# A change to a kernel

A Trainium2 kernel in Tile for eight cores. Each change is traced through the code before it is run; then its result is given, and at the end why.

## The inputs

From the reference program:

~~~python
D_MODEL = 1024
BATCH = 1
SEQ = 4096
DEPTH = 1
N_META = 16
N_Q_HEADS = 8
N_KV_HEADS = 2
HEAD_DIM = 64
Q_GROUP = N_Q_HEADS // N_KV_HEADS
ATTN_DIM = N_Q_HEADS * HEAD_DIM
KV_DIM = N_KV_HEADS * HEAD_DIM
WINDOW = 128
BLK = 128
PAD = BLK - N_META
N_BUCKETS = 32
MAX_DISTANCE = 128
CONV_CH = D_MODEL // 2
CONV_W = 3
IN_PROJ = ATTN_DIM + 2 * KV_DIM + 3 * CONV_CH
MIX_DIM = ATTN_DIM + CONV_CH
SPLITS = (ATTN_DIM, ATTN_DIM + KV_DIM, ATTN_DIM + 2 * KV_DIM,
          ATTN_DIM + 2 * KV_DIM + CONV_CH, ATTN_DIM + 2 * KV_DIM + 2 * CONV_CH)
N_GROUPS = 4
EXPERTS_PER_GROUP = 8
N_EXPERTS = N_GROUPS * EXPERTS_PER_GROUP
TOP_K = 2
D_EXPERT = D_MODEL // 2
MOE_BLK = 128
EPS = 1e-6
NEG_INF = -1e30
kernel_name = 'hymba_swa_sink_shortconv_hier_moe'
_drawn_inputs = setup_float32
def setup_float32(seed: int = 0) -> dict:
    key = jax.random.key(0)
    ks = jax.random.split(key, 20)
    f32 = jnp.float32
    def nrm(k, shape, scale):
        return jax.random.normal(k, shape, f32) * scale
    def gain(k, shape):
        return 1.0 + 0.02 * jax.random.normal(k, shape, f32)
    return {
        'x': nrm(ks[0], (BATCH, SEQ, D_MODEL), 1.0),
        'meta_tokens': nrm(ks[1], (N_META, D_MODEL), 1.0),
        'rel_bias': nrm(ks[2], (N_BUCKETS, N_Q_HEADS), 0.2),
        'mix_norm_g': gain(ks[3], (DEPTH, D_MODEL)),
        'w_in': nrm(ks[4], (DEPTH, D_MODEL, IN_PROJ), D_MODEL ** -0.5),
        'q_norm_g': gain(ks[5], (DEPTH, HEAD_DIM)),
        'k_norm_g': gain(ks[6], (DEPTH, HEAD_DIM)),
        'attn_sinks': nrm(ks[7], (DEPTH, N_Q_HEADS), 0.5),
        'conv_w': nrm(ks[8], (DEPTH, CONV_W, CONV_CH), CONV_W ** -0.5),
        'attn_out_norm_g': gain(ks[9], (DEPTH, ATTN_DIM)),
        'conv_out_norm_g': gain(ks[10], (DEPTH, CONV_CH)),
        'w_out': nrm(ks[11], (DEPTH, MIX_DIM, D_MODEL), MIX_DIM ** -0.5),
        'ffn_norm_g': gain(ks[12], (DEPTH, D_MODEL)),
        'w_group_router': nrm(ks[13], (DEPTH, D_MODEL, N_GROUPS), D_MODEL ** -0.5),
        'b_group_router': nrm(ks[14], (DEPTH, N_GROUPS), 0.01),
        'w_expert_router': nrm(ks[15], (DEPTH, D_MODEL, N_GROUPS, EXPERTS_PER_GROUP), D_MODEL ** -0.5),
        'b_expert_router': nrm(ks[16], (DEPTH, N_GROUPS, EXPERTS_PER_GROUP), 0.01),
        'w_gate': nrm(ks[17], (DEPTH, N_EXPERTS, D_MODEL, D_EXPERT), D_MODEL ** -0.5),
        'w_up': nrm(ks[18], (DEPTH, N_EXPERTS, D_MODEL, D_EXPERT), D_MODEL ** -0.5),
        'w_down': nrm(ks[19], (DEPTH, N_EXPERTS, D_EXPERT, D_MODEL), D_EXPERT ** -0.5),
    }
def setup_float32(seed=0):
    import zlib
    import numpy as np
    out = dict(_drawn_inputs(seed))
    spreads = {}
    factors = {'q_norm_g': 2.948,
     'k_norm_g': 2.941,
     'attn_sinks': 64.0,
     'attn_out_norm_g': 11.251,
     'conv_out_norm_g': 10.965,
     'b_group_router': 25.205,
     'b_expert_router': 21.337,
     'ffn_norm_g': 6.099}
    for name, (base, spread) in spreads.items():
        noise = np.random.default_rng([zlib.crc32(name.encode()), seed]).standard_normal(out[name].shape)
        drawn = base * np.exp(spread * noise) if base else spread * noise
        out[name] = __import__('jax').numpy.asarray(drawn.astype(out[name].dtype))
    for name, factor in factors.items():
        out[name] = (out[name] * factor).astype(out[name].dtype)
    return out
def setup_inputs():
    return {k: jnp.asarray(v).astype(jnp.bfloat16) for k, v in setup_float32(0).items()}
~~~

## The kernel

This version passes the check below. Parts that the changes do not touch are left out, as marked.

~~~python
import math
import ml_dtypes
import numpy as np
import concourse.bass as bass
from concourse import mybir
from concourse.libnrt import PhysicalAddress, get_dma_mask_from_physical, logical_to_physical_core_id
from concourse.kernels.custom_comms.mesh import tile_mesh_allgather_device, tile_mesh_alltoall_device
RG = [list(range(8))]
BF = mybir.dt.bfloat16
F32 = mybir.dt.float32
F16 = mybir.dt.float16
FR = mybir.dt.float32r
I32 = mybir.dt.int32
U32 = mybir.dt.uint32
AF = mybir.ActivationFunctionType
OP = mybir.AluOpType
AX = mybir.AxisListType
CAP = 128
NX = 256
KB = 1024
EPS = 1e-6
def input_shard_spec():
    return {}
def _bucket_table():
    n = np.arange(256)
    nf = np.maximum(n, 1).astype(np.float32)
    large = 16 + (np.log(nf / np.float32(16)) / math.log(128 / 16) * 16).astype(np.int32)
    b = np.where(n < 16, n, np.minimum(large, 31))
    oh = np.zeros((32, 384), np.float32)
    neg = np.full((8, 384), -1e30, np.float32)
    for j in range(128, 256):
        oh[b[255 - j], j] = 1.0
        neg[:, j] = 0.0
    return oh, neg
# ... lines 35 to 43 left out
    orders = [sorted(specs, key=key) for key in keys]
# ... lines 45 to 65 left out
class Mem:
    def __init__(self, pool, limit, table):
        self.pool, self.table = pool, table
        size = {}
        for n, (shape, dtype, t0, t1, bufs) in table.items():
            per = -(-int(np.prod(shape[1:])) * mybir.dt.size(dtype) // 128) * 128
            size[n] = (per * bufs, t0, t1)
        self.offs = _place(size, limit)
        self.size = size
    def __call__(self, name):
        shape, dtype, t0, t1, bufs = self.table[name]
        off, per = self.offs[name], self.size[name][0] // bufs
        if bufs == 1:
            return self.pool.tile(list(shape), dtype, name=name, offset=off)
        return [self.pool.tile(list(shape), dtype, name=f"{name}_{i}", offset=off + i * per) for i in range(bufs)]
def kernel(tc, ins, outs):
# ... lines 82 to 84 left out
    pid = nc.partition_id()
# ... lines 86 to 93 left out
    cf_np = np.concatenate([eye, bd, np.tile(rowc, (128, 1)), np.arange(256, dtype=np.float32)[None].repeat(128, 0)], 1)
# ... lines 95 to 109 left out
    toep_d = nc.dram_tensor("toep", [8, 384], BF)
    NS = 8 * CAP
    send_d = [nc.dram_tensor("send_d", [NS, 1024], BF)] * 2
    recv_d = [nc.dram_tensor(f"recv_d{p}", [NS, 1024], BF) for p in range(2)]
    yrecv_d = [nc.dram_tensor(f"yrecv_d{p}", [NS, 1024], BF) for p in range(2)]
    gath_d = [nc.dram_tensor(f"gath_d{p}", [7, 128, 2, 1024], BF) for p in range(2)]
    with tc.sbuf_pool(name="cst", bufs=1) as cst, tc.sbuf_pool(name="small", bufs=2) as sm, \
            tc.sbuf_pool(name="big", bufs=1) as bigp, tc.psum_pool(name="ps", bufs=1) as ps:
        table = {
            "xt": ([128, 5, 1024], BF, 0, 5, 1),
            "wkb": ([128, 8, 128], BF, 0, 1, 1),
            "wqr": ([128, 8, 512], FR, 0, 1, 1),
            "wkr": ([128, 8, 256], FR, 0, 1, 1),
            "wr_": ([128, 8, 1664], BF, 0, 4, 1),
            "gb": ([128, 1024], BF, 0, 0.5, 1),
            "zt": ([128, 1024], BF, 0, 1.4, 1),
            "wrt": ([128, 8, 36], BF, 0, 1.6, 1),
            "mr": ([1, 512], BF, 0, 2, 1),
            "toe": ([8, 384], BF, 0, 1, 1),
            "ohs": ([32, 384], BF, 0, 1, 1),
            "negs": ([8, 384], F32, 0, 1, 1),
            "kz": ([128, 2, 2, 640], FR, 0, 4.3, 1),
            "vz": ([128, 5, 2, 192], F16, 0, 4.3, 1),
            "bias": ([128, 8, 256], BF, 0, 4.3, 1),
            "hnr": ([128, 8, 640], FR, 0, 1, 1),
            "hnh": ([128, 8, 640], F16, 0, 4, 1),
            "hn": ([128, 1024], F32, 0, 0.5, 2),
            "qT": ([128, 4, 512], FR, 0.9, 4.3, 1),
            "sq": ([128, 512], FR, 0.9, 1, 2),
            "rs": ([128, 512], F32, 0.9, 1, 2),
            "cT0": ([128, 4, 256], FR, 1.5, 3, 1),
            "cT1": ([128, 4, 256], FR, 3.5, 5, 1),
            "csq": ([128, 4, 256], BF, 1.5, 4, 1),
# ... lines 143 to 146 left out
            "aT0": ([128, 4, 256], FR, 1.5, 3, 1),
            "aT1": ([128, 4, 256], FR, 3.5, 5, 1),
            "asq": ([128, 4, 256], BF, 1.5, 4.3, 1),
            "p_": ([128, 4, 256], F16, 1.5, 4.3, 2),
            "pn": ([128, 4, 256], F16, 1.5, 4.3, 2),
            "pts": ([128, 2, 2, 2, 128], F16, 1.5, 4.3, 2),
            "ht0": ([128, 2, 1024], F32, 3, 10, 1),
            "ht1": ([128, 2, 1024], F32, 5, 10, 1),
            "hx0": ([128, 2, 1024], BF, 3, 3.5, 1),
            "hx1": ([128, 2, 1024], BF, 5, 5.5, 1),
            "hTr": ([128, 8, 128], F32, 3, 5, 2),
            "XT": ([128, 8, NX], BF, 5.6, 8, 4),
            "xg": ([128, 1024], BF, 4.1, 8, 8),
            "act": ([128, 4, NX], BF, 5.6, 8, 2),
# ... lines 161 to 163 left out
            "mine0": ([128, 2, 1024], BF, 6.6, 10, 1),
            "mine1": ([128, 2, 1024], BF, 8.5, 10, 1),
        }
        for el, (tg, tu, td) in enumerate(((1.6, 1.6, 1.6), (1.6, 4.1, 4.1), (4.1, 4.6, 4.6), (4.6, 4.6, 5.6))):
            table[f"wg{el}"] = ([128, 8, 512], BF, tg, 8, 1)
            table[f"wu{el}"] = ([128, 8, 512], BF, tu, 8, 1)
            table[f"wd{el}"] = ([128, 4, 1024], BF, td, 8, 1)
        M = Mem(bigp, 188 * KB, table)
        def big(shape=(128, 1024), dtype=F32, name="big"):
            return ps.tile(list(shape), dtype, name=name, tag="big", bufs=2)
        def mid(shape=(128, 512), dtype=F32, name="mid"):
            return ps.tile(list(shape), dtype, name=name, tag="mid", bufs=2)
        def cvp(shape=(128, 512), dtype=F32, name="cv"):
            return ps.tile(list(shape), dtype, name=name, tag="cv", bufs=2)
        sml = mid
        def after(d_, deps):
            for g_ in deps:
                tc.add_manual_dep(d_.ins, g_.ins.name, mybir.DependencyInfo(mybir.DependencyClass.Sync, mybir.DependencyReason.DATA), reason="order of the DMAs")
        xt = M("xt")
        rb = cst.tile([32, 8], BF, name="rb")
        nc.sync.dma_start(out=rb[:], in_=ins["rel_bias"][:, :])
        ohs = M("ohs")
        nc.sync.dma_start(out=ohs[:], in_=oh_d[:])
        negs = M("negs")
        nc.sync.dma_start(out=negs[:], in_=neg_d[:])
        pnz = (pid + 7) // 8
        xs = x[0, bass.ds(pid * 512, 512)].rearrange("(t p) d -> p t d", p=128)
        for t in range(4):
            nc.sync.dma_start(out=xt[:, t + 1], in_=xs[:, t])
        cf = cst.tile([128, 354], F32, name="cf")
        nc.sync.dma_start(out=cf[:], in_=cf_d[:])
        idf = cf[:, 0:128]
        io32, iog, drow = cf[:, 256:288], cf[:, 288:320], cf[:, 320:352]
        jcol = cf[:, 352:354]
        gb = M("gb")
        nc.sync.dma_start(out=gb[:], in_=ins["mix_norm_g"][0].partition_broadcast(128))
        x32 = x[0].rearrange("(b p) d -> b p d", p=128)
        halo = nc.sync.dma_start(out=xt[:, 0], in_=x32[bass.ds((pid * 4 - pnz).with_bounds(min_val=0, max_val=31), 1)].rearrange("o p d -> p (o d)"))
        nc.sync.dma_start(out=xt[112:128, 0], in_=ins["meta_tokens"][:, :], cond=(pid < 1))
        w_in = ins["w_in"][0].rearrange("(k p) n -> p k n", p=128)
        wqr = M("wqr")
        wkb = M("wkb")
# ... lines 206 to 210 left out
        cb = cst.tile([128, 512], BF, name="cb")
        nc.sync.dma_start(out=cb[:], in_=cb_d[:])
        idb, exch, tri_b, ones_b = cb[:, 0:128], cb[:, 128:256], cb[:, 256:384], cb[:, 384:512]
        prow = cst.tile([32, 128], BF, name="prow")
# ... lines 215 to 219 left out
        for j in range(2):
            nc.sync.dma_start(out=prow[28:29, j * 64:(j + 1) * 64], in_=ins["q_norm_g"][0:1, :])
            nc.sync.dma_start(out=prow[29:30, j * 64:(j + 1) * 64], in_=ins["k_norm_g"][0:1, :])
        wr_ = M("wr_")
        for k in range(0, 8, 4):
            nc.sync.dma_start(out=wr_[:, k:k + 4], in_=w_in[:, k:k + 4, 640:2304])
        sinkb = cst.tile([128, 8], BF, name="sinkb")
        nc.sync.dma_start(out=sinkb[:], in_=ins["attn_sinks"][0].partition_broadcast(128))
        mr = M("mr")
        nc.sync.dma_start(out=mr[:], in_=mrow_d[:][bass.ds(pnz.with_bounds(min_val=0, max_val=1), 1)])
        pmask = cst.tile([128, 8], F32, name="pmask")
        nc.sync.dma_start(out=pmask[:], in_=pm_d[:][bass.ds(pid, 1)].rearrange("o e -> (o e)").partition_broadcast(128))
        brt = cst.tile([128, 36], BF, name="brt")
        nc.sync.dma_start(out=brt[:, 0:4], in_=ins["b_group_router"][0].partition_broadcast(128))
        nc.sync.dma_start(out=brt[:, 4:36], in_=ins["b_expert_router"][0].rearrange("g e -> (g e)").partition_broadcast(128))
        gfb = cst.tile([128, 1024], BF, name="gfb")
# ... lines 236 to 241 left out
        eps = cst.tile([128, 1], F32, name="eps")
        nc.vector.memset(eps[:], EPS)
        idh = cst.tile([128, 128], F16, name="idh")
        nc.vector.tensor_copy(idh[:], idf)
        bdr = cst.tile([128, 128], FR, name="bdr")
        nc.vector.tensor_copy(bdr[:], cf[:, 128:256])
        kz = M("kz")
        vz = M("vz")
        nc.gpsimd.memset(kz[:].bitcast(F32), 0.0)
        nc.gpsimd.memset(vz[:], 0.0)
        bias = M("bias")
        hnr = M("hnr")
        hnh = M("hnh")
        hns = M("hn")
        qT = M("qT")
        sqs = M("sq")
        rss = M("rs")
        prm = cst.tile([128, 32], F32, name="prm")
        wrr = cst.tile([128, 8, 36], F32, name="wrr")
# ... lines 261 to 266 left out
        ss = cst.tile([128, 5], F32, name="ss")
        for n_, i in enumerate([1, 2, 3, 4, 0]):
            junk = sm.tile([128, 1024], BF, name="junk", bufs=1)
            nc.scalar.activation(junk[:], xt[:, i], AF.Square, accum_out=ss[:, i:i + 1])
            rst = sm.tile([128, 1], F32, name="rst")
            nc.scalar.activation(rst[:], ss[:, i:i + 1], AF.Ln, bias=eps[:], scale=1 / 1024.)
            nc.scalar.activation(rst[:], rst[:], AF.Exp, scale=-0.5)
            hn = hns[n_ % 2]
            nc.vector.scalar_tensor_tensor(hn[:], xt[:, i], rst[:], gb[:], op0=OP.mult, op1=OP.mult)
            tp = big([128, 8, 128])
            for k in range(8):
                nc.tensor.transpose(tp[:, k], hn[:, k * 128:(k + 1) * 128], idf)
            ts_ = slice(i * 128, (i + 1) * 128)
            nc.vector.tensor_copy(hnr[:, 0:4, ts_], tp[:, 0:4])
# ... lines 281 to 293 left out
        nc.vector.tensor_copy(prm[:], pstb[:, 0:32])
        nc.vector.tensor_scalar(prm[:, 28:29], prm[:, 28:29], 0.125, None, op0=OP.mult)
        nsink = cst.tile([128, 8], F32, name="nsink")
        nc.vector.tensor_scalar(nsink[:], sinkb[:], -1.0, None, op0=OP.mult)
        cnt_ = [0]
        def qk_norm(psm, n, g, dsts):
            i = cnt_[0] % 2
            cnt_[0] += 1
            sq, rs = sqs[i], rss[i]
            nc.scalar.activation(sq[:, 0:n], psm[:, 0:n], AF.Square)
            pm = big()
            nc.tensor.matmul(pm[:, 0:n], bdr[:], sq[:, 0:n], start=True, stop=True)
            nc.scalar.activation(rs[:, 0:n], pm[:, 0:n], AF.Ln, bias=eps[:])
            nc.scalar.activation(rs[:, 0:n], rs[:, 0:n], AF.Exp, scale=-0.5)
            for (lo, hi, d) in dsts:
                nc.vector.scalar_tensor_tensor(d, psm[lo:hi, 0:n], g[lo:hi], rs[lo:hi, 0:n], op0=OP.mult, op1=OP.mult)
        pend = []
        for m in range(4):
            p = (mid, cvp)[m % 2]()
            for k in range(8):
                nc.tensor.matmul(p[:], wqr[:, k, m * 128:(m + 1) * 128], hnr[:, k, 128:640], start=k == 0, stop=k == 7)
            qk_norm(p, 512, prm[:, 28:29], [(0, 128, qT[:, m])])
        for (c0, n) in ((128, 512), (0, 128)):
            for kv in range(2):
                p = (mid, cvp)[kv]()
                for k in range(8):
                    nc.tensor.matmul(p[:, 0:n], wkr[:, k, kv * 128:128 + kv * 128], hnr[:, k, c0:c0 + n], start=k == 0, stop=k == 7)
                qk_norm(p, n, prm[:, 29:30], [(0, 64, kz[0:64, kv, 0, c0:c0 + n]), (64, 128, kz[64:128, kv, 1, c0:c0 + n])])
        cTp = [M(f"cT{p}") for p in range(2)]
        csq = M("csq")
        us = M("u")
        ccss = M("ccs")
        ysb = M("y")
        for i in range(5):
            p = (mid, cvp)[i % 2]()
            for k in range(8):
                nc.tensor.matmul(p[:, 0:128], hnh[:, k, i * 128:(i + 1) * 128], wr_[:, k, 0:128], start=k == 0, stop=k == 7)
            nc.vector.tensor_copy(vz[:, i, :, 64:128], p[:, 0:128].rearrange("p (a d) -> p a d", a=2))
        for k in range(8):
            nc.vector.tensor_scalar(wrr[:, k], wrt[:, k], prm[:, k:k + 1], None, op0=OP.mult)
        zd = nc.sync.dma_start(out=send_d[0][:].rearrange("(a p) d -> p a d", p=128), in_=zt[:].unsqueeze(1).to_broadcast([128, NS // 128, 1024]))
        after(zd, [biasd])
        def conv(part):
            cT = cTp[part]
            t0 = 126 + 256 * part
            for c in range(4):
                u, y, ccs = us[c % 2], ysb[c % 2], ccss[c % 2]
                pcc = cvp()
                for k in range(8):
                    nc.tensor.matmul(pcc[:, 0:258], wr_[:, k, 640 + c * 128:768 + c * 128], hnh[:, k, t0:t0 + 258], start=k == 0, stop=k == 7)
                nc.scalar.copy(ccs[:], pcc[:, 0:258])
                pch = cvp()
                for k in range(8):
                    nc.tensor.matmul(pch[:, 0:258], wr_[:, k, 1152 + c * 128:1280 + c * 128], hnh[:, k, t0:t0 + 258], start=k == 0, stop=k == 7)
                nc.vector.tensor_tensor(u[:], pch[:, 0:258], ccs[:], op=OP.mult)
                nc.vector.tensor_scalar(y[:], u[:, 0:256], prm[:, 16 + c:17 + c], None, op0=OP.mult)
                nc.vector.scalar_tensor_tensor(y[:], u[:, 1:257], prm[:, 20 + c:21 + c], y[:], op0=OP.mult, op1=OP.add)
                nc.vector.scalar_tensor_tensor(y[:], u[:, 2:258], prm[:, 24 + c:25 + c], y[:], op0=OP.mult, op1=OP.add)
                pcb = cvp()
                for k in range(8):
                    nc.tensor.matmul(pcb[:, 0:256], wr_[:, k, 128 + c * 128:256 + c * 128], hnh[:, k, t0 + 2:t0 + 258], start=k == 0, stop=k == 7)
                nc.vector.tensor_tensor(cT[:, c], pcb[:, 0:256], y[:], op=OP.mult)
                nc.scalar.activation(csq[:, c], cT[:, c], AF.Square)
                nc.scalar.activation(cT[:, c], cT[:, c], AF.Copy, scale=prm[:, 12 + c:13 + c])
        aTp = [M(f"aT{p}") for p in range(2)]
        asq = M("asq")
        pbs = M("p_")
        pns = M("pn")
        ptss = M("pts")
        htp = [M(f"ht{p}") for p in range(2)]
        hxp = [M(f"hx{p}") for p in range(2)]
        hTrs = M("hTr")
        W = []
        for el in range(4):
            wg = M(f"wg{el}")
            wu = M(f"wu{el}")
            wd = M(f"wd{el}")
            W.append((wg, wu, wd))
        wdma = [word]
        def load_w(el, which=(0, 1, 2), deps=()):
            ei = pid * 4 + el
            for i in which:
                src = ins[("w_gate", "w_up", "w_down")[i]]
                d_ = nc.sync.dma_start(out=W[el][i][:], in_=src[0, bass.ds(ei, 1)].rearrange("o (k p) f -> p (o k) f", p=128))
                after(d_, [*deps, wdma[max(0, len(wdma) - 2)]])
                wdma.append(d_)
# ... lines 380 to 383 left out
        yts = M("yt")
        ygs = M("yg")
        minep = [M(f"mine{p}") for p in range(2)]
        def attention(part):
            aT = aTp[part]
            for bl in range(2):
                b = part * 2 + bl
                bs = slice(bl * 128, (bl + 1) * 128)
                for kv in range(2):
                    S = big([128, 2, 512])
                    for j in range(2):
                        hp = kv * 2 + j
                        nc.tensor.matmul(S[:, j], qT[:, hp, b * 128:(b + 1) * 128], kz[:, kv, :, b * 128:b * 128 + 256], start=True, stop=False)
                        if b == 0:
                            nc.tensor.matmul(S[:, j], ones_b[0:1, :], mr[:], start=False, stop=False)
                        nc.tensor.matmul(S[:, j], exch, bias[:, 2 * hp:2 * hp + 2], start=False, stop=True)
                    Sv = S[:].rearrange("p j (h s) -> p (j h) s", h=2)
                    hs = slice(kv * 4, kv * 4 + 4)
                    nm = sm.tile([128, 4], F32, name="nm")
                    nc.vector.tensor_reduce(nm[:], Sv, axis=AX.X, op=OP.max)
                    nc.vector.scalar_tensor_tensor(nm[:], nm[:], -1.0, nsink[:, hs], op0=OP.mult, op1=OP.min)
                    es = sm.tile([128, 4], F32, name="es")
                    nc.vector.tensor_tensor(es[:], nm[:], nsink[:, hs], op=OP.subtract)
                    p_, pn, pts = pbs[kv], pns[kv], ptss[kv]
                    den = sm.tile([128, 4], F32, name="den")
                    for h in range(4):
                        nc.scalar.activation(p_[:, h], Sv[:, h], AF.Exp, bias=nm[:, h:h + 1], accum_out=den[:, h:h + 1])
                    nc.scalar.activation(es[:], es[:], AF.Exp)
                    nc.vector.tensor_tensor(den[:], den[:], es[:], op=OP.add)
                    nc.vector.reciprocal(den[:], den[:])
                    for h in range(4):
                        nc.vector.tensor_scalar(pn[:, h], p_[:, h], den[:, h:h + 1], None, op0=OP.mult)
                    ptp = mid([128, 2, 2, 2, 128], F16)
                    for h in range(4):
                        for sh in range(2):
                            nc.tensor.transpose(ptp[:, sh, h % 2, h // 2], pn[:, h, sh * 128:(sh + 1) * 128], idh[:])
                    nc.scalar.copy(pts[:], ptp[:])
                    po = mid([128, 2, 128])
                    n = 0
                    for sh in range(2):
                        for par in range(2):
                            nc.tensor.matmul(po[:], vz[:, b + sh, kv, 64 - 64 * par:192 - 64 * par], pts[:, sh, par], start=n == 0, stop=n == 3)
                            n += 1
                    nc.vector.tensor_tensor(aT[:, kv * 2:kv * 2 + 2, bs], po[:], prm[:, 8 + kv * 2:10 + kv * 2].unsqueeze(2).to_broadcast([128, 2, 128]), op=OP.mult)
                    nc.scalar.activation(asq[:, kv * 2:kv * 2 + 2, bs], po[:], AF.Square)
        R = cst
        gates, rowis, gris, nis = [], [], [], []
        r2s = [[], []]
        def outproj(part):
            aT, cT, ht, hx = aTp[part], cTp[part], htp[part], hxp[part]
            lg = R.tile([128, 2, 40], F32, name=f"lg{part}")
            nc.vector.memset(lg[:, :, 4:8], -3e38)
            rn = R.tile([128, 2, 2], F32, name=f"rn{part}")
            for which, sq_ in ((0, csq), (1, asq)):
                pss = mid([128, 2, 2])
                for t in range(2):
                    for c in range(4):
                        nc.tensor.matmul(pss[:, t], sq_[:, c, t * 128:(t + 1) * 128], ones_b[:, 0:2], start=c == 0, stop=c == 3)
                nc.scalar.activation(rn[:, which], pss[:, :, 0], AF.Ln, bias=eps[:], scale=1 / 512.)
                nc.scalar.activation(rn[:, which], rn[:, which], AF.Exp, scale=-0.5)
            for t in range(2):
                bs = slice(t * 128, (t + 1) * 128)
                for hf in range(2):
                    hs_ = slice(hf * 512, (hf + 1) * 512)
                    ppc = mid()
                    for c in range(4):
                        nc.tensor.matmul(ppc[:], cT[:, c, bs], wor[:, 4 + c, hs_], start=c == 0, stop=c == 3)
                    nc.vector.scalar_tensor_tensor(ht[:, t, hs_], ppc[:], rn[:, 0, t:t + 1], xt[:, part * 2 + t + 1, hs_], op0=OP.mult, op1=OP.add)
                    ppa = mid()
                    for c in range(4):
                        nc.tensor.matmul(ppa[:], aT[:, c, bs], wor[:, c, hs_], start=c == 0, stop=c == 3)
                    nc.vector.scalar_tensor_tensor(ht[:, t, hs_], ppa[:], rn[:, 1, t:t + 1], ht[:, t, hs_], op0=OP.mult, op1=OP.add)
            for t in range(2):
                junk = sm.tile([128, 1024], BF, name="junk", bufs=1)
                r2 = R.tile([128, 1], F32, name=f"r2{part}{t}")
                r2s[part].append(r2)
                nc.scalar.activation(junk[:], ht[:, t], AF.Square, accum_out=r2[:])
                nc.scalar.activation(r2[:], r2[:], AF.Ln, bias=eps[:], scale=1 / 1024.)
                nc.scalar.activation(r2[:], r2[:], AF.Exp, scale=-0.5)
                hTr = hTrs[t]
                for hf in range(2):
                    tp = mid([128, 4, 128])
                    for k in range(4):
                        nc.tensor.transpose(tp[:, k], ht[:, t, hf * 512 + k * 128:hf * 512 + (k + 1) * 128], idf)
                    if hf == 0:
                        nc.vector.tensor_copy(hTr[:, 0:4], tp[:])
                    else:
                        nc.scalar.copy(hTr[:, 4:8], tp[:])
                pl = mid([128, 36])
                for k in range(8):
                    nc.tensor.matmul(pl[:], hTr[:, k], wrr[:, k], start=k == 0, stop=k == 7)
                nc.vector.scalar_tensor_tensor(lg[:, t, 0:4], pl[:, 0:4], r2[:], brt[:, 0:4], op0=OP.mult, op1=OP.add)
                nc.vector.scalar_tensor_tensor(lg[:, t, 8:40], pl[:, 4:36], r2[:], brt[:, 4:36], op0=OP.mult, op1=OP.add)
            with tc.high_priority():
                route(part, lg, hx)
        def make_hx(part, t):
            nc.vector.scalar_tensor_tensor(hxp[part][:, t], htp[part][:, t], r2s[part][t][:], gfb[:], op0=OP.mult, op1=OP.mult)
        def route(part, lg, hx):
            g8 = R.tile([128, 2, 8], F32, name=f"g8{part}")
            gi8 = R.tile([128, 2, 8], U32, name=f"gi8{part}")
            e8 = R.tile([128, 2, 8], F32, name=f"e8{part}")
            ei8 = R.tile([128, 2, 8], U32, name=f"ei8{part}")
            gif = R.tile([128, 2], F32, name=f"gif{part}")
            eif = R.tile([128, 2, 2], F32, name=f"eif{part}")
# ... lines 488 to 492 left out
            msk = R.tile([128, 2, 32], F32, name=f"msk{part}")
            nc.vector.tensor_tensor(msk[:], iog.unsqueeze(1).to_broadcast([128, 2, 32]), gif[:].unsqueeze(2).to_broadcast([128, 2, 32]), op=OP.not_equal)
            em = R.tile([128, 2, 32], F32, name=f"em{part}")
# ... lines 496 to 501 left out
            oh1 = R.tile([128, 2, 2, 32], F32, name=f"oh1{part}")
# ... lines 503 to 505 left out
            ohb = R.tile([128, 2, 32], BF, name=f"ohb{part}")
# ... lines 507 to 513 left out
            cnt = R.tile([128, 32], F32, name=f"cnt{part}")
            nc.vector.tensor_copy(cnt[:], rk[:, 2])
            cntall = R.tile([128, 8, 32], F32, name=f"cntall{part}")
            tile_mesh_allgather_device(tc, cntall[:], cnt[:], "R p f -> S p R f", replica_groups=RG)
            bse = R.tile([128, 8, 4], F32, name=f"bse{part}")
# ... lines 519 to 523 left out
            pos = R.tile([128, 2, 32], F32, name=f"pos{part}")
            nc.vector.tensor_tensor(pos[:], rk[:, 0:2], bse[:].rearrange("p d e -> p (d e)").unsqueeze(1).to_broadcast([128, 2, 32]), op=OP.add)
            pen = R.tile([128, 2, 32], F32, name=f"pen{part}")
# ... lines 527 to 529 left out
            rows = R.tile([128, 2, 2], F32, name=f"rows{part}")
            tmp = sm.tile([128, 2, 2, 32], F32, name="tmp")
            nc.vector.tensor_tensor(tmp[:], oh1[:], pos[:].unsqueeze(1).to_broadcast([128, 2, 2, 32]), op=OP.mult)
            nc.vector.tensor_reduce(rows[:], tmp[:], axis=AX.X, op=OP.add)
            rowi = R.tile([128, 2, 2], I32, name=f"rowi{part}")
            nc.vector.tensor_copy(rowi[:], rows[:])
            rowc_ = R.tile([128, 2, 2], I32, name=f"rowc{part}")
            nc.vector.tensor_scalar(rowc_[:], rows[:], float(NS - 1), None, op0=OP.min)
            rowis.append(rowc_)
            for t in range(2):
                make_hx(part, t)
            sc = []
            for t in range(2):
                for j in range(2):
# ... lines 544 to 550 left out
            ge = R.tile([128, 2, 4], F32, name=f"ge{part}")
            gs = R.tile([128, 2], F32, name=f"gs{part}")
# ... lines 553 to 555 left out
            d21 = R.tile([128, 2], F32, name=f"d21{part}")
            nc.vector.tensor_tensor(d21[:], e8[:, :, 1], e8[:, :, 0], op=OP.subtract)
            nc.scalar.activation(d21[:], d21[:], AF.Exp)
            gate = R.tile([128, 2, 2], F32, name=f"gate{part}")
            t1 = R.tile([128, 2], F32, name=f"t1{part}")
# ... lines 561 to 565 left out
            cr = R.tile([128, 8, 4], F32, name=f"cr{part}")
            nc.vector.tensor_copy(cr[:], ca)
            rb_ = R.tile([128, 9, 4], F32, name=f"rbs{part}")
# ... lines 569 to 572 left out
            ce = R.tile([128, 8, 4], F32, name=f"ce{part}")
# ... lines 574 to 576 left out
            dl = R.tile([128, 8, 4], F32, name=f"dl{part}")
# ... lines 578 to 580 left out
            ca_, cb_ = ce, R.tile([128, 8, 4], F32, name=f"cumb{part}")
            cc_ = R.tile([128, 8, 4], F32, name=f"cumc{part}")
# ... lines 583 to 586 left out
            le = R.tile([128, 4, 2, 8], F32, name=f"le{part}")
# ... lines 588 to 590 left out
            gr = R.tile([128, 4, 2], F32, name=f"gr{part}")
# ... lines 592 to 594 left out
            gri = R.tile([128, 4, 2], I32, name=f"gri{part}")
            nc.vector.tensor_copy(gri[:], gr[:])
            ni = R.tile([128, 4], I32, name=f"ni{part}")
            nc.vector.tensor_scalar(ni[:], cum[:, 7], 4.0, float(NX), op0=OP.max, op1=OP.min)
            nb = R.tile([128, 4], I32, name=f"nb{part}")
# ... lines 600 to 602 left out
            gci = R.tile([128, 4, 2], I32, name=f"gci{part}")
# ... lines 604 to 608 left out
        def fetch(part, el):
            XT = XTs[el]
            for i in range(2):
                xg = xgs[xcnt[0] % 8]
                xcnt[0] += 1
                g_ = nc.gpsimd.indirect_dma_start(
                    out=xg[:], out_offset=None, in_=recv_d[part][:],
                    in_offset=bass.IndirectOffsetOnAxis(ap=gris[part][1][:, el, i:i + 1], axis=0))
                for o_ in ysc[part]:
                    tc.declare_no_dep(g_.ins, o_.ins, reason="disjoint rows")
                xga[part].append((el, g_))
                xp = mid([128, 8, 128], BF)
                for k in range(8):
                    nc.tensor.transpose(xp[:, k], xg[:, k * 128:(k + 1) * 128], idb)
                nc.vector.tensor_copy(XT[:, :, i * 128:(i + 1) * 128], xp[:])
        def expert(part, el):
            wg, wu, wd = W[el]
            XT, act = XTs[el], acts[el % 2]
            E_ = mybir.EngineType
# ... lines 628 to 673 left out
        def give_back(part):
            tile_mesh_alltoall_device(tc, yrecv_d[part][:].flatten(), recv_d[part][:].flatten(), "R (S c) -> S (R c)", replica_groups=RG)
        def combine(part):
# ... lines 677 to 689 left out
            with tc.collective(replica_groups=RG, shared_outs=[gd[:]], sems=2) as cc:
                passed = cc.remote_sem_update_broadcast(cc.sems[1]).ins
                for arm in tc.SwitchCoreId([mybir.EngineType.Pool], n=512):
# ... lines 693 to 695 left out
                    if rank == 0:
                        cc.wait_inc(cc.sems[0], sum(bin(m).count("1") for m in masks.values()), acquire=[gd[:]])
                    else:
                        pa = PhysicalAddress.from_phys(phys[0])
                        cc.remote_dma(gd[rank - 1], mine[:], remote_sem=cc.sems[0], pid=pa.pnc, routing_id=pa.rid,
                                      dma_engine_mask=masks[rank])
                cc.wait_inc(cc.sems[1], passed.remote_sem_inc(), acquire=[gd[:]])
            po_ = out[0].rearrange("(r q t p) d -> r q p t d", q=2, t=2, p=128)
            nc.sync.dma_start(out=po_[0, part], in_=mine[:], cond=(pid < 1))
            for r in range(1, 8):
                nc.sync.dma_start(out=po_[r, part], in_=gd[r - 1], cond=(pid < 1))
        load_w(0)
        load_w(1, (0,))
        attention(0)
        conv(0)
        outproj(0)
        attention(1)
        conv(1)
        outproj(1)
        for t_ in (yts[1], *sgs):
            nc.vector.memset(t_[:], 0.0)
        gus = [big([128, 2, 2, NX], name=f"gu{i}") for i in range(2)]
        for g_ in gus:
            nc.vector.memset(g_[:], 0.0)
        for el in range(4):
            fetch(0, el)
        g0 = [g_ for (_, g_) in xga[0]]
        load_w(1, (1, 2), g0)
        load_w(2, (0, 1, 2), g0)
        load_w(3, (0, 1, 2), g0)
        prev = None
        for part in range(2):
# ... lines 728 to 742 left out
~~~

## The check

Each version is built for the chip and then run in the instruction-level simulator with its race detector on. The run must end, and the outputs must be finite and agree with the reference within bounds. A version can fail by a data race, a semaphore race, a deadlock, NaN or inf, wrong values, a read of memory that it has not written, or a refusal by the build. The simulator fills memory that was never written with NaN and refuses most reads of bytes that still belong to an earlier tile. Tile gives a tile its slot at its first write; tiles of one tag take their slots in the order in which the code first writes them, while other ready work may be reordered; a deadlock over slots is found when the kernel is built.

## Change 1, to the kernel above

~~~diff
--- before.py
+++ after.py
@@ -116,11 +116,14 @@
     with tc.sbuf_pool(name="cst", bufs=1) as cst, tc.sbuf_pool(name="small", bufs=2) as sm, \
             tc.sbuf_pool(name="big", bufs=1) as bigp, tc.psum_pool(name="ps", bufs=1) as ps:
         table = {
-            "xt": ([128, 5, 1024], BF, 0, 5, 1),
+            "xh": ([128, 1024], BF, 0, 0.5, 1),
+            "xt0": ([128, 2, 1024], BF, 0, 3, 1),
+            "xt1": ([128, 2, 1024], BF, 0, 5, 1),
             "wkb": ([128, 8, 128], BF, 0, 1, 1),
             "wqr": ([128, 8, 512], FR, 0, 1, 1),
             "wkr": ([128, 8, 256], FR, 0, 1, 1),
-            "wr_": ([128, 8, 1664], BF, 0, 4, 1),
+            "wv": ([128, 8, 128], BF, 0, 1.4, 1),
+            "wr_": ([128, 8, 1536], BF, 0, 4, 1),
             "gb": ([128, 1024], BF, 0, 0.5, 1),
             "zt": ([128, 1024], BF, 0, 1.4, 1),
             "wrt": ([128, 8, 36], BF, 0, 1.6, 1),
@@ -128,13 +131,14 @@
             "toe": ([8, 384], BF, 0, 1, 1),
             "ohs": ([32, 384], BF, 0, 1, 1),
             "negs": ([8, 384], F32, 0, 1, 1),
-            "kz": ([128, 2, 2, 640], FR, 0, 4.3, 1),
+            "kT": ([128, 2, 640], FR, 0.9, 4.3, 1),
             "vz": ([128, 5, 2, 192], F16, 0, 4.3, 1),
             "bias": ([128, 8, 256], BF, 0, 4.3, 1),
             "hnr": ([128, 8, 640], FR, 0, 1, 1),
             "hnh": ([128, 8, 640], F16, 0, 4, 1),
             "hn": ([128, 1024], F32, 0, 0.5, 2),
-            "qT": ([128, 4, 512], FR, 0.9, 4.3, 1),
+            "qT0": ([128, 4, 256], FR, 0.9, 3, 1),
+            "qT1": ([128, 4, 256], FR, 0.9, 4.3, 1),
             "sq": ([128, 512], FR, 0.9, 1, 2),
             "rs": ([128, 512], F32, 0.9, 1, 2),
             "cT0": ([128, 4, 256], FR, 1.5, 3, 1),
@@ -148,12 +152,12 @@
             "aT1": ([128, 4, 256], FR, 3.5, 5, 1),
             "asq": ([128, 4, 256], BF, 1.5, 4.3, 1),
             "p_": ([128, 4, 256], F16, 1.5, 4.3, 2),
-            "pn": ([128, 4, 256], F16, 1.5, 4.3, 2),
             "pts": ([128, 2, 2, 2, 128], F16, 1.5, 4.3, 2),
             "ht0": ([128, 2, 1024], F32, 3, 10, 1),
             "ht1": ([128, 2, 1024], F32, 5, 10, 1),
             "hx0": ([128, 2, 1024], BF, 3, 3.5, 1),
             "hx1": ([128, 2, 1024], BF, 5, 5.5, 1),
+            "hg": ([128, 1024], F32, 3, 3.5, 1),
             "hTr": ([128, 8, 128], F32, 3, 5, 2),
             "XT": ([128, 8, NX], BF, 5.6, 8, 4),
             "xg": ([128, 1024], BF, 4.1, 8, 8),
@@ -164,7 +168,7 @@
             "mine0": ([128, 2, 1024], BF, 6.6, 10, 1),
             "mine1": ([128, 2, 1024], BF, 8.5, 10, 1),
         }
-        for el, (tg, tu, td) in enumerate(((1.6, 1.6, 1.6), (1.6, 4.1, 4.1), (4.1, 4.6, 4.6), (4.6, 4.6, 5.6))):
+        for el, (tg, tu, td) in enumerate(((1.6, 1.6, 1.6), (1.6, 1.6, 4.1), (4.1, 4.1, 4.6), (4.6, 4.6, 5.6))):
             table[f"wg{el}"] = ([128, 8, 512], BF, tg, 8, 1)
             table[f"wu{el}"] = ([128, 8, 512], BF, tu, 8, 1)
             table[f"wd{el}"] = ([128, 4, 1024], BF, td, 8, 1)
@@ -179,7 +183,9 @@
         def after(d_, deps):
             for g_ in deps:
                 tc.add_manual_dep(d_.ins, g_.ins.name, mybir.DependencyInfo(mybir.DependencyClass.Sync, mybir.DependencyReason.DATA), reason="order of the DMAs")
-        xt = M("xt")
+        xh = M("xh")
+        xtp = [M(f"xt{p}") for p in range(2)]
+        xts = [xh[:]] + [xtp[t // 2][:, t % 2] for t in range(4)]
         rb = cst.tile([32, 8], BF, name="rb")
         nc.sync.dma_start(out=rb[:], in_=ins["rel_bias"][:, :])
         ohs = M("ohs")
@@ -189,7 +195,7 @@
         pnz = (pid + 7) // 8
         xs = x[0, bass.ds(pid * 512, 512)].rearrange("(t p) d -> p t d", p=128)
         for t in range(4):
-            nc.sync.dma_start(out=xt[:, t + 1], in_=xs[:, t])
+            nc.sync.dma_start(out=xts[t + 1], in_=xs[:, t])
         cf = cst.tile([128, 354], F32, name="cf")
         nc.sync.dma_start(out=cf[:], in_=cf_d[:])
         idf = cf[:, 0:128]
@@ -198,8 +204,8 @@
         gb = M("gb")
         nc.sync.dma_start(out=gb[:], in_=ins["mix_norm_g"][0].partition_broadcast(128))
         x32 = x[0].rearrange("(b p) d -> b p d", p=128)
-        halo = nc.sync.dma_start(out=xt[:, 0], in_=x32[bass.ds((pid * 4 - pnz).with_bounds(min_val=0, max_val=31), 1)].rearrange("o p d -> p (o d)"))
-        nc.sync.dma_start(out=xt[112:128, 0], in_=ins["meta_tokens"][:, :], cond=(pid < 1))
+        halo = nc.sync.dma_start(out=xh[:], in_=x32[bass.ds((pid * 4 - pnz).with_bounds(min_val=0, max_val=31), 1)].rearrange("o p d -> p (o d)"))
+        nc.sync.dma_start(out=xh[112:128], in_=ins["meta_tokens"][:, :], cond=(pid < 1))
         w_in = ins["w_in"][0].rearrange("(k p) n -> p k n", p=128)
         wqr = M("wqr")
         wkb = M("wkb")
@@ -220,9 +226,11 @@
         for j in range(2):
             nc.sync.dma_start(out=prow[28:29, j * 64:(j + 1) * 64], in_=ins["q_norm_g"][0:1, :])
             nc.sync.dma_start(out=prow[29:30, j * 64:(j + 1) * 64], in_=ins["k_norm_g"][0:1, :])
+        wv = M("wv")
+        nc.sync.dma_start(out=wv[:], in_=w_in[:, :, 640:768])
         wr_ = M("wr_")
         for k in range(0, 8, 4):
-            nc.sync.dma_start(out=wr_[:, k:k + 4], in_=w_in[:, k:k + 4, 640:2304])
+            nc.sync.dma_start(out=wr_[:, k:k + 4], in_=w_in[:, k:k + 4, 768:2304])
         sinkb = cst.tile([128, 8], BF, name="sinkb")
         nc.sync.dma_start(out=sinkb[:], in_=ins["attn_sinks"][0].partition_broadcast(128))
         mr = M("mr")
@@ -245,15 +253,14 @@
         nc.vector.tensor_copy(idh[:], idf)
         bdr = cst.tile([128, 128], FR, name="bdr")
         nc.vector.tensor_copy(bdr[:], cf[:, 128:256])
-        kz = M("kz")
+        kT = M("kT")
         vz = M("vz")
-        nc.gpsimd.memset(kz[:].bitcast(F32), 0.0)
         nc.gpsimd.memset(vz[:], 0.0)
         bias = M("bias")
         hnr = M("hnr")
         hnh = M("hnh")
         hns = M("hn")
-        qT = M("qT")
+        qTp = [M(f"qT{p}") for p in range(2)]
         sqs = M("sq")
         rss = M("rs")
         prm = cst.tile([128, 32], F32, name="prm")
@@ -267,12 +274,12 @@
         ss = cst.tile([128, 5], F32, name="ss")
         for n_, i in enumerate([1, 2, 3, 4, 0]):
             junk = sm.tile([128, 1024], BF, name="junk", bufs=1)
-            nc.scalar.activation(junk[:], xt[:, i], AF.Square, accum_out=ss[:, i:i + 1])
+            nc.scalar.activation(junk[:], xts[i], AF.Square, accum_out=ss[:, i:i + 1])
             rst = sm.tile([128, 1], F32, name="rst")
             nc.scalar.activation(rst[:], ss[:, i:i + 1], AF.Ln, bias=eps[:], scale=1 / 1024.)
             nc.scalar.activation(rst[:], rst[:], AF.Exp, scale=-0.5)
             hn = hns[n_ % 2]
-            nc.vector.scalar_tensor_tensor(hn[:], xt[:, i], rst[:], gb[:], op0=OP.mult, op1=OP.mult)
+            nc.vector.scalar_tensor_tensor(hn[:], xts[i], rst[:], gb[:], op0=OP.mult, op1=OP.mult)
             tp = big([128, 8, 128])
             for k in range(8):
                 nc.tensor.transpose(tp[:, k], hn[:, k * 128:(k + 1) * 128], idf)
@@ -305,20 +312,19 @@
             nc.tensor.matmul(pm[:, 0:n], bdr[:], sq[:, 0:n], start=True, stop=True)
             nc.scalar.activation(rs[:, 0:n], pm[:, 0:n], AF.Ln, bias=eps[:])
             nc.scalar.activation(rs[:, 0:n], rs[:, 0:n], AF.Exp, scale=-0.5)
-            for (lo, hi, d) in dsts:
-                nc.vector.scalar_tensor_tensor(d, psm[lo:hi, 0:n], g[lo:hi], rs[lo:hi, 0:n], op0=OP.mult, op1=OP.mult)
-        pend = []
+            for (cs, d) in dsts:
+                nc.vector.scalar_tensor_tensor(d, psm[:, cs], g, rs[:, cs], op0=OP.mult, op1=OP.mult)
         for m in range(4):
             p = (mid, cvp)[m % 2]()
             for k in range(8):
                 nc.tensor.matmul(p[:], wqr[:, k, m * 128:(m + 1) * 128], hnr[:, k, 128:640], start=k == 0, stop=k == 7)
-            qk_norm(p, 512, prm[:, 28:29], [(0, 128, qT[:, m])])
+            qk_norm(p, 512, prm[:, 28:29], [(slice(0, 256), qTp[0][:, m]), (slice(256, 512), qTp[1][:, m])])
         for (c0, n) in ((128, 512), (0, 128)):
             for kv in range(2):
                 p = (mid, cvp)[kv]()
                 for k in range(8):
                     nc.tensor.matmul(p[:, 0:n], wkr[:, k, kv * 128:128 + kv * 128], hnr[:, k, c0:c0 + n], start=k == 0, stop=k == 7)
-                qk_norm(p, n, prm[:, 29:30], [(0, 64, kz[0:64, kv, 0, c0:c0 + n]), (64, 128, kz[64:128, kv, 1, c0:c0 + n])])
+                qk_norm(p, n, prm[:, 29:30], [(slice(0, n), kT[:, kv, c0:c0 + n])])
         cTp = [M(f"cT{p}") for p in range(2)]
         csq = M("csq")
         us = M("u")
@@ -327,7 +333,7 @@
         for i in range(5):
             p = (mid, cvp)[i % 2]()
             for k in range(8):
-                nc.tensor.matmul(p[:, 0:128], hnh[:, k, i * 128:(i + 1) * 128], wr_[:, k, 0:128], start=k == 0, stop=k == 7)
+                nc.tensor.matmul(p[:, 0:128], hnh[:, k, i * 128:(i + 1) * 128], wv[:, k], start=k == 0, stop=k == 7)
             nc.vector.tensor_copy(vz[:, i, :, 64:128], p[:, 0:128].rearrange("p (a d) -> p a d", a=2))
         for k in range(8):
             nc.vector.tensor_scalar(wrr[:, k], wrt[:, k], prm[:, k:k + 1], None, op0=OP.mult)
@@ -336,32 +342,33 @@
         def conv(part):
             cT = cTp[part]
             t0 = 126 + 256 * part
+            tap = nc.vector
             for c in range(4):
                 u, y, ccs = us[c % 2], ysb[c % 2], ccss[c % 2]
                 pcc = cvp()
                 for k in range(8):
-                    nc.tensor.matmul(pcc[:, 0:258], wr_[:, k, 640 + c * 128:768 + c * 128], hnh[:, k, t0:t0 + 258], start=k == 0, stop=k == 7)
+                    nc.tensor.matmul(pcc[:, 0:258], wr_[:, k, 512 + c * 128:640 + c * 128], hnh[:, k, t0:t0 + 258], start=k == 0, stop=k == 7)
                 nc.scalar.copy(ccs[:], pcc[:, 0:258])
                 pch = cvp()
                 for k in range(8):
-                    nc.tensor.matmul(pch[:, 0:258], wr_[:, k, 1152 + c * 128:1280 + c * 128], hnh[:, k, t0:t0 + 258], start=k == 0, stop=k == 7)
+                    nc.tensor.matmul(pch[:, 0:258], wr_[:, k, 1024 + c * 128:1152 + c * 128], hnh[:, k, t0:t0 + 258], start=k == 0, stop=k == 7)
                 nc.vector.tensor_tensor(u[:], pch[:, 0:258], ccs[:], op=OP.mult)
-                nc.vector.tensor_scalar(y[:], u[:, 0:256], prm[:, 16 + c:17 + c], None, op0=OP.mult)
-                nc.vector.scalar_tensor_tensor(y[:], u[:, 1:257], prm[:, 20 + c:21 + c], y[:], op0=OP.mult, op1=OP.add)
-                nc.vector.scalar_tensor_tensor(y[:], u[:, 2:258], prm[:, 24 + c:25 + c], y[:], op0=OP.mult, op1=OP.add)
+                tap.tensor_scalar(y[:], u[:, 0:256], prm[:, 16 + c:17 + c], None, op0=OP.mult)
+                tap.scalar_tensor_tensor(y[:], u[:, 1:257], prm[:, 20 + c:21 + c], y[:], op0=OP.mult, op1=OP.add)
+                tap.scalar_tensor_tensor(y[:], u[:, 2:258], prm[:, 24 + c:25 + c], y[:], op0=OP.mult, op1=OP.add)
                 pcb = cvp()
                 for k in range(8):
-                    nc.tensor.matmul(pcb[:, 0:256], wr_[:, k, 128 + c * 128:256 + c * 128], hnh[:, k, t0 + 2:t0 + 258], start=k == 0, stop=k == 7)
+                    nc.tensor.matmul(pcb[:, 0:256], wr_[:, k, c * 128:128 + c * 128], hnh[:, k, t0 + 2:t0 + 258], start=k == 0, stop=k == 7)
                 nc.vector.tensor_tensor(cT[:, c], pcb[:, 0:256], y[:], op=OP.mult)
                 nc.scalar.activation(csq[:, c], cT[:, c], AF.Square)
                 nc.scalar.activation(cT[:, c], cT[:, c], AF.Copy, scale=prm[:, 12 + c:13 + c])
         aTp = [M(f"aT{p}") for p in range(2)]
         asq = M("asq")
         pbs = M("p_")
-        pns = M("pn")
         ptss = M("pts")
         htp = [M(f"ht{p}") for p in range(2)]
         hxp = [M(f"hx{p}") for p in range(2)]
+        hg = M("hg")
         hTrs = M("hTr")
         W = []
         for el in range(4):
@@ -370,6 +377,7 @@
             wd = M(f"wd{el}")
             W.append((wg, wu, wd))
         wdma = [word]
+        stores = []
         def load_w(el, which=(0, 1, 2), deps=()):
             ei = pid * 4 + el
             for i in which:
@@ -393,10 +401,11 @@
                     S = big([128, 2, 512])
                     for j in range(2):
                         hp = kv * 2 + j
-                        nc.tensor.matmul(S[:, j], qT[:, hp, b * 128:(b + 1) * 128], kz[:, kv, :, b * 128:b * 128 + 256], start=True, stop=False)
+                        nc.tensor.matmul(S[:, j], exch, bias[:, 2 * hp:2 * hp + 2], start=True, stop=False)
                         if b == 0:
                             nc.tensor.matmul(S[:, j], ones_b[0:1, :], mr[:], start=False, stop=False)
-                        nc.tensor.matmul(S[:, j], exch, bias[:, 2 * hp:2 * hp + 2], start=False, stop=True)
+                        for a in range(2):
+                            nc.tensor.matmul(S[:, j, a * 256:(a + 1) * 256], qTp[part][a * 64:(a + 1) * 64, hp, bs], kT[a * 64:(a + 1) * 64, kv, b * 128:b * 128 + 256], start=False, stop=a == 1)
                     Sv = S[:].rearrange("p j (h s) -> p (j h) s", h=2)
                     hs = slice(kv * 4, kv * 4 + 4)
                     nm = sm.tile([128, 4], F32, name="nm")
@@ -404,7 +413,7 @@
                     nc.vector.scalar_tensor_tensor(nm[:], nm[:], -1.0, nsink[:, hs], op0=OP.mult, op1=OP.min)
                     es = sm.tile([128, 4], F32, name="es")
                     nc.vector.tensor_tensor(es[:], nm[:], nsink[:, hs], op=OP.subtract)
-                    p_, pn, pts = pbs[kv], pns[kv], ptss[kv]
+                    p_, pts = pbs[kv], ptss[kv]
                     den = sm.tile([128, 4], F32, name="den")
                     for h in range(4):
                         nc.scalar.activation(p_[:, h], Sv[:, h], AF.Exp, bias=nm[:, h:h + 1], accum_out=den[:, h:h + 1])
@@ -412,11 +421,11 @@
                     nc.vector.tensor_tensor(den[:], den[:], es[:], op=OP.add)
                     nc.vector.reciprocal(den[:], den[:])
                     for h in range(4):
-                        nc.vector.tensor_scalar(pn[:, h], p_[:, h], den[:, h:h + 1], None, op0=OP.mult)
+                        nc.vector.tensor_scalar(p_[:, h], p_[:, h], den[:, h:h + 1], None, op0=OP.mult)
                     ptp = mid([128, 2, 2, 2, 128], F16)
                     for h in range(4):
                         for sh in range(2):
-                            nc.tensor.transpose(ptp[:, sh, h % 2, h // 2], pn[:, h, sh * 128:(sh + 1) * 128], idh[:])
+                            nc.tensor.transpose(ptp[:, sh, h % 2, h // 2], p_[:, h, sh * 128:(sh + 1) * 128], idh[:])
                     nc.scalar.copy(pts[:], ptp[:])
                     po = mid([128, 2, 128])
                     n = 0
@@ -448,7 +457,7 @@
                     ppc = mid()
                     for c in range(4):
                         nc.tensor.matmul(ppc[:], cT[:, c, bs], wor[:, 4 + c, hs_], start=c == 0, stop=c == 3)
-                    nc.vector.scalar_tensor_tensor(ht[:, t, hs_], ppc[:], rn[:, 0, t:t + 1], xt[:, part * 2 + t + 1, hs_], op0=OP.mult, op1=OP.add)
+                    nc.vector.scalar_tensor_tensor(ht[:, t, hs_], ppc[:], rn[:, 0, t:t + 1], xtp[part][:, t, hs_], op0=OP.mult, op1=OP.add)
                     ppa = mid()
                     for c in range(4):
                         nc.tensor.matmul(ppa[:], aT[:, c, bs], wor[:, c, hs_], start=c == 0, stop=c == 3)
@@ -460,6 +469,8 @@
                 nc.scalar.activation(junk[:], ht[:, t], AF.Square, accum_out=r2[:])
                 nc.scalar.activation(r2[:], r2[:], AF.Ln, bias=eps[:], scale=1 / 1024.)
                 nc.scalar.activation(r2[:], r2[:], AF.Exp, scale=-0.5)
+                if part == 0:
+                    make_hx(part, t)
                 hTr = hTrs[t]
                 for hf in range(2):
                     tp = mid([128, 4, 128])
@@ -474,9 +485,16 @@
                     nc.tensor.matmul(pl[:], hTr[:, k], wrr[:, k], start=k == 0, stop=k == 7)
                 nc.vector.scalar_tensor_tensor(lg[:, t, 0:4], pl[:, 0:4], r2[:], brt[:, 0:4], op0=OP.mult, op1=OP.add)
                 nc.vector.scalar_tensor_tensor(lg[:, t, 8:40], pl[:, 4:36], r2[:], brt[:, 4:36], op0=OP.mult, op1=OP.add)
+            if part == 1:
+                for t in range(2):
+                    make_hx(part, t)
             with tc.high_priority():
                 route(part, lg, hx)
         def make_hx(part, t):
+            if part == 0:
+                nc.gpsimd.tensor_tensor(hg[:], htp[part][:, t], gfb[:], op=OP.mult)
+                nc.scalar.activation(hxp[part][:, t], hg[:], AF.Copy, scale=r2s[part][t][:])
+                return
             nc.vector.scalar_tensor_tensor(hxp[part][:, t], htp[part][:, t], r2s[part][t][:], gfb[:], op0=OP.mult, op1=OP.mult)
         def route(part, lg, hx):
             g8 = R.tile([128, 2, 8], F32, name=f"g8{part}")
@@ -536,8 +554,6 @@
             rowc_ = R.tile([128, 2, 2], I32, name=f"rowc{part}")
             nc.vector.tensor_scalar(rowc_[:], rows[:], float(NS - 1), None, op0=OP.min)
             rowis.append(rowc_)
-            for t in range(2):
-                make_hx(part, t)
             sc = []
             for t in range(2):
                 for j in range(2):
@@ -701,11 +717,13 @@
                                       dma_engine_mask=masks[rank])
                 cc.wait_inc(cc.sems[1], passed.remote_sem_inc(), acquire=[gd[:]])
             po_ = out[0].rearrange("(r q t p) d -> r q p t d", q=2, t=2, p=128)
-            nc.sync.dma_start(out=po_[0, part], in_=mine[:], cond=(pid < 1))
-            for r in range(1, 8):
-                nc.sync.dma_start(out=po_[r, part], in_=gd[r - 1], cond=(pid < 1))
+            for r in range(8):
+                d_ = nc.sync.dma_start(out=po_[r, part], in_=gd[r - 1] if r else mine[:], cond=(pid < 1))
+                if part == 0:
+                    after(d_, stores[-2:-1])
+                    stores.append(d_)
         load_w(0)
-        load_w(1, (0,))
+        load_w(1, (0, 1))
         attention(0)
         conv(0)
         outproj(0)
@@ -713,14 +731,16 @@
         conv(1)
         outproj(1)
         for t_ in (yts[1], *sgs):
-            nc.vector.memset(t_[:], 0.0)
+            n_ = t_[:].flatten().shape[-1] if False else (1024 if t_ is yts[1] else 512)
+            dst = t_[:] if t_ is yts[1] else t_[:].rearrange("p a b -> p (a b)")
+            nc.scalar.activation(dst.rearrange("p (a b) -> p a b", b=128), ones_b.unsqueeze(1).to_broadcast([128, n_ // 128, 128]), AF.Copy, scale=0.0)
         gus = [big([128, 2, 2, NX], name=f"gu{i}") for i in range(2)]
         for g_ in gus:
-            nc.vector.memset(g_[:], 0.0)
+            nc.scalar.activation(g_[:].rearrange("p a b c -> p (a b c)").rearrange("p (a b) -> p a b", b=128), ones_b.unsqueeze(1).to_broadcast([128, 8, 128]), AF.Copy, scale=0.0)
         for el in range(4):
             fetch(0, el)
         g0 = [g_ for (_, g_) in xga[0]]
-        load_w(1, (1, 2), g0)
+        load_w(1, (2,), g0)
         load_w(2, (0, 1, 2), g0)
         load_w(3, (0, 1, 2), g0)
         prev = None
~~~

### Trace

1. The hunks in order.
 - Table: `xt` becomes `xh`, `xt0`, `xt1`. `wr_` gives up 128 columns to `wv`. `kz` becomes `kT`, and `qT` becomes `qT0` and `qT1`. `pn` goes, `hg` arrives, and `wu1` and `wu2` start earlier.
 - Input DMAs: targets become `xts[...]` and `xh`. `wv` gets its own DMA and `wr_` loads columns 768:2304.
 - The memset of `kz` goes.
 - `qk_norm`: takes column slices instead of partition ranges.
 - V and conv: column offsets of the weights shift by 128. `tap = nc.vector`.
 - Attention scores: the bias matmul opens the group. Two 64-row matmuls replace one 128-row matmul. The probabilities are scaled in place.
 - `make_hx`: moved into `outproj`. Part 0 goes through gpsimd and scalar by way of `hg`.
 - Stores: one loop with manual dependencies.
 - `load_w(1, ...)` is split differently, and the zeroing of `yts[1]`, `sgs` and `gus` moves to the scalar engine.

2. Inputs. `xts` is `[xh, xt0[:,0], xt0[:,1], xt1[:,0], xt1[:,1]]`. The loop `for t in range(4)` writes `xts[1]` to `xts[4]`, and the two halo DMAs write `xh`. The norm loop reads 1, 2, 3, 4, 0, and `outproj(part)` reads `xtp[part][:, t]`, formerly `xt[:, part*2+t+1]`. These are the same rows: part 1, t=1 was index 4 and is now `xt1[:,1]`. All are written first.

3. Weights. `wr_` now begins at column 768. Gate B is at `c*128`, from 0 to 511. C is at `512 + c*128`, and h at `1024 + c*128`, which ends at 1536 for c=3. Each equals the old offset less 128. `wv` covers 640:768, the old `wr_[:, k, 0:128]`. Closed.

4. Does `kT` lose data that the zeros of `kz` gave? For (128,512), `kT[:, kv, 128:640]` is written; for (0,128), `kT[:, kv, 0:128]`. With kv 0 and 1 the whole tile is written. The old destinations were partitions 0:64 and 64:128 of one product, so `kT` holds both halves. `qTp[0]` takes query columns 0:256 and `qTp[1]` 256:512. With `bs` = `bl*128`, part 1, bl=1 reads old columns 384:512. No byte is unwritten.

5. Are the scores numerically the same? Old: a contraction over 128 rows against `kz[:, kv, :, ...]`, with zeros separating the heads. New: a=0 contracts rows 0:64 into columns 0:256, and a=1 contracts rows 64:128 into 256:512. Same sums. The bias matmul with `start=True` writes all 512 columns, so bits are set over the bank, and the later matmuls add. On hardware `stop` on the last one only is harmless, since the Trainium skill, PSUM page, says `last_mm` has no observable effect there.

6. Which array rows and banks do these two matmuls use? `S = big([128, 2, 512])` in fp32 has 2 KiB per j, one bank each. Trip b=0, kv=0, j=0: the bias matmul (128 rows), the mask row (1 row), then a=0 with operands at partitions 0:64, row tile 0, writing bytes 0:1024 of bank S[:,0], and a=1 with operands at partitions 64:128, row tile 64, writing bytes 1024:2048 of the same bank. Both write all four quadrants. The middle trip b=2, kv=0 is the same without the mask. The last, b=3, kv=1, j=1, does it in bank S[:,1].

7. Is anything ordering a=1 after a=0? They write disjoint columns, and neither reads the other. Both are on the tensor queue, so Tile leaves only queue order. The Trainium skill, on TensorE, has matmuls of different row groups running concurrently, about 4 ns apart. The PSUM page states that two TensorE writes from different row tiles of one tiling mode into one bank × quadrant raise `PSUM_COLLISION`, and that software must synchronise them. Both new matmuls use 64-row tiles and write all 128 output partitions, so they share a mode. Queue order is not enough across row tiles, and disjoint columns do not help. In the old code the 128-row operand padded with zeros in `kz` kept this pair from arising. The mask matmul beside full-array ones is a separate matter, and with b above 0 the pair arises without it. No semaphore and no other bank stands between a=0 and a=1. This is a finding.

8. In-place probabilities: `p_[:, h]` is read and written by one vector instruction at the same addresses, and then transposed. The next `Exp` into `pbs[kv]` is ordered after the transposes by tile tracking. Closed.

9. `make_hx` for part 0: gpsimd reads `htp` (SBUF), `gfb` (SBUF) and writes `hg` (SBUF), so no PSUM operand appears. `hg` has one buffer: t=1 waits for the scalar copy of t=0. `r2s[part][t]` is appended and computed before the call, and `ht` is complete after the earlier loop. For part 1 the call now precedes `route`. Legal and ordered.

10. Slots and space. `xt0` ends at 3 where `ht0` begins, and one instruction reads the former and writes the latter. The old `xt` and `ht1` met at 5 in the same way; the treatment of equal times lies in `_place`, which is left out. Around 1.6 to 4.1 per partition, `wu1` adds 8 KiB, while `kT` saves 5 KiB and `pn` 4 KiB. From 3 to 3.5 `hg` adds 4 KiB, but `xt0` and `qT0` end at 3. Growth is small; a total cannot be formed.

11. `load_w(1, (0, 1))` precedes attention, matching `wu1` from 1.6, and `load_w(1, (2,), g0)` loads the rest, so nothing is missed. Stores: `stores[-2:-1]` is empty for r=0 and r=1, and for r=2 names the store of r=0, so it points backwards and makes no cycle.

12. Zeroing: `AF.Copy` of finite `ones_b` with scale 0.0 gives 0. Each `gus` tile is 2·2·256 = 1024 columns, and 8·128 = 1024. fp32 into PSUM is allowed for the scalar engine. The shapes of `yt` and `sgs` are left out.

13. Weighing. Only steps 6 and 7 leave a failure standing: two unordered TensorE writes from row tiles 0 and 64 into one bank of `S`, in every trip of attention from its first. The slot question of step 10 is only possible. The values themselves agree, so the expected end is a PSUM bank conflict reported as a race. The remaining doubt is whether the detector treats row tiles on one queue as concurrent.

Verdict before the run: it fails with a data race (chance of passing: 36 in 100).

### Result

The version failed with a data race.

~~~text
concourse.bass_interp.WorkerRaceCondition: Worker process crashed during simulation: 1 (exit code 1), 2 (exit code 1), 3 (exit code 1), 4 (exit code 1), 5 (exit code 1), 6 (exit code 1), 7 (exit code 1), 8 (exit code 1)
Worker 1 raised bass_rust.PsumBankConflict: PSUM bank conflict (core 0): PE WRITE(big_560) and the earlier PE WRITE(big_560) both use PSUM bank 4, partitions 0-31, and nothing orders them: the earlier instruction is PE instruction #201 and engine PE is only synchronized with PE instructions through #148. PSUM collision: two Tensor Engine matmuls from different row tiles (stationary operands at SBUF partitions 0 and 64, tiling mode 64x128) write the same PSUM bank quadrant (partitions 0-127 and 0-127) without ordering. The PE array runs different row tiles of one tiling mode concurrently; on tr [cut]
Prior Instruction I-563 :  PE Matmult out=[dt.float32@big_560_set:[[1024, 128], [1, 256]]] in=[dt.float32r@kT_186_set:[[1280, 64], [1, 256]], dt.float32r@qT0_194_set:[[1024, 64], [1, 128]]] start_tensor_calc=False stop_tensor_calc=False tile_size=(64, 128) tile_position=(0, 0)  layer=timed_kernel
Current Instruction I-564 :  PE Matmult out=[dt.float32@big_560_set+256:[[1024, 128], [1, 256]]] in=[dt.float32r@kT_186_set+81920:[[1280, 64], [1, 256]], dt.float32r@qT0_194_set+65536:[[1024, 64], [1, 128]]] start_tensor_calc=False stop_tensor_calc=True tile_size=(64, 128) tile_position=(64, 0)  layer=timed_kernel
Prior Instruction Traceback:
File "kernel.py", line 727, in kernel
attention(0)
File "kernel.py", line 408, in attention
nc.tensor.matmul(S[:, j, a * 256:(a + 1) * 256], qTp[part][a * 64:(a + 1) * 64, hp, bs], kT[a * 64:(a + 1) * 64, kv, b * 128:b * 128 + 256], start=False, stop=a == 1)
~~~

## Trying a fix

Step 7 found this fault. I-563 is `a=0`, position (0, 0), and I-564 is `a=1`, position (64, 0), both in bank 4 for `j=0`. Indexing the banks of `S` by `a` gives each 64-row tile its own bank; the mask goes ahead of the full-array bias matmul.

~~~diff
--- before.py
+++ after.py
@@ -400,15 +400,15 @@
                 for kv in range(2):
                     S = big([128, 2, 512])
-                    for j in range(2):
-                        hp = kv * 2 + j
-                        nc.tensor.matmul(S[:, j], exch, bias[:, 2 * hp:2 * hp + 2], start=True, stop=False)
+                    bkv = bias[:, kv * 4:kv * 4 + 4].rearrange("p (j a) s -> p a j s", a=2)
+                    for a in range(2):
                         if b == 0:
-                            nc.tensor.matmul(S[:, j], ones_b[0:1, :], mr[:], start=False, stop=False)
-                        for a in range(2):
-                            nc.tensor.matmul(S[:, j, a * 256:(a + 1) * 256], qTp[part][a * 64:(a + 1) * 64, hp, bs], kT[a * 64:(a + 1) * 64, kv, b * 128:b * 128 + 256], start=False, stop=a == 1)
-                    Sv = S[:].rearrange("p j (h s) -> p (j h) s", h=2)
+                            nc.tensor.matmul(S[:, a], ones_b[0:1, :], mr[:], start=True, stop=False)
+                        nc.tensor.matmul(S[:, a], exch, bkv[:, a], start=b != 0, stop=False)
+                        for j in range(2):
+                            nc.tensor.matmul(S[:, a, j * 256:(j + 1) * 256], qTp[part][a * 64:(a + 1) * 64, kv * 2 + j, bs], kT[a * 64:(a + 1) * 64, kv, b * 128:b * 128 + 256], start=False, stop=j == 1)
+                    Sv = S[:].rearrange("p a (j s) -> p j a s", j=2)
                     hs = slice(kv * 4, kv * 4 + 4)
                     nm = sm.tile([128, 4], F32, name="nm")
-                    nc.vector.tensor_reduce(nm[:], Sv, axis=AX.X, op=OP.max)
+                    nc.vector.tensor_reduce(nm[:].rearrange("p (j a) -> p j a", a=2), Sv, axis=AX.X, op=OP.max)
                     nc.vector.scalar_tensor_tensor(nm[:], nm[:], -1.0, nsink[:, hs], op0=OP.mult, op1=OP.min)
                     es = sm.tile([128, 4], F32, name="es")
@@ -417,5 +417,5 @@
                     den = sm.tile([128, 4], F32, name="den")
                     for h in range(4):
-                        nc.scalar.activation(p_[:, h], Sv[:, h], AF.Exp, bias=nm[:, h:h + 1], accum_out=den[:, h:h + 1])
+                        nc.scalar.activation(p_[:, h], Sv[:, h // 2, h % 2], AF.Exp, bias=nm[:, h:h + 1], accum_out=den[:, h:h + 1])
                     nc.scalar.activation(es[:], es[:], AF.Exp)
                     nc.vector.tensor_tensor(den[:], den[:], es[:], op=OP.add)
~~~

Bank `a` of `S` now receives 64-row matmuls from one row tile only, plus full-array bias and, for b = 0, the mask ahead of that bias. The view restores head order j, a for the maximum and the exponentials, and no tile grows. The new risk is the strided bias view. An ordering fault elsewhere in the change could still have been hidden; passing is more likely than not. Chance of passing: 77 in 100.

The patched version passed the check.

The passing run confirms the bank split and the strided bias view; the patched version was not run on a chip. The patch cures the fault. Moving the mask ahead of the bias was never run alone, so its need is not proven. The patch also puts bank 1's full-array bias matmul between the matmuls of row tile 0 and those of row tile 64 in each trip. Their writes go to different banks of `S`, so the cure does not rest on that order.

## Why change 1 failed

The rule that decides the case is on the Trainium skill's PSUM page: TensorE writes from different row tiles of one tiling mode may not reach one bank and quadrant unordered. Before the change, the 128-row matmul over the zero-padded `kz` left no second row tile. A chip would be harmed too: the page measured error 1004 at four or more fp32 columns per matmul, and these write 256.

The trace in hindsight. The verdict before the run was right. Steps 6 and 7 decided it, and both hold.

The result settles the doubt in step 13: the detector does treat row tiles on one queue as concurrent. Step 10's slot question at time 3 rested on the left-out `_place`; the patched version leaves the table as it was and passed, so the table did no harm in that run. Step 12 left the `yt` and `sgs` shapes open; the lines that zero them are also unchanged in the patched version.

To carry over. When a full-height matmul is split into matmuls on partition ranges that start at different row tiles, check that outputs from different row tiles of one tiling mode do not share a PSUM bank and quadrant unless something orders the writes, because disjoint columns and issue order on the tensor queue do not separate them.
